# A change to a kernel

A Trainium2 kernel in Tile. Each change is traced through the code before it is run; then its result is given, and at the end why.

## The inputs

From the reference program:

~~~python
D_MODEL = 1024
BATCH = 1
SEQ = 256
DEPTH = 2
EPS = 1e-6
D_FF = -(-8 * D_MODEL // (3 * 256)) * 256
POOL_WINDOWS = (2, 4, 8, 16)
POOL_WIDTH = D_MODEL // 2
POOL_GROUP = POOL_WIDTH // len(POOL_WINDOWS)
HGRN_HEADS = 4
HGRN_DK = 128
HGRN_DV = (D_MODEL // 2) // HGRN_HEADS
HGRN_CHUNK = 64
HGRN_KW = HGRN_HEADS * HGRN_DK
HGRN_VW = HGRN_HEADS * HGRN_DV
HYB_IN = POOL_WIDTH + 2 * HGRN_KW + 2 * HGRN_VW
HYB_OUT = POOL_WIDTH + HGRN_VW
DIL_GROUPS = ((128, 1), (512, 4), (2048, 16))
ATT_HEADS_PER_GROUP = 8
ATT_HEAD_DIM = 64
ATT_GROUP_WIDTH = ATT_HEADS_PER_GROUP * ATT_HEAD_DIM
N_ATT_HEADS = len(DIL_GROUPS) * ATT_HEADS_PER_GROUP
ATT_QKV = 3 * len(DIL_GROUPS) * ATT_GROUP_WIDTH
ATT_OUT = ATT_GROUP_WIDTH
REL_BUCKETS = 32
REL_MAX_DIST = 2048
N_HYB = (DEPTH + 1) // 2
N_ATT = DEPTH // 2
D_MIX = D_MODEL
FOX_HEADS = 8
FOX_HEAD_DIM = 64
FOX_WIDTH = FOX_HEADS * FOX_HEAD_DIM
Q_BLOCK = 128
S5_WIDTH = D_MIX - FOX_WIDTH
S5_GROUP = 16
S5_STATE = 64
def setup_inputs(seed=0):
    out = dict(first_inputs(seed))
    for name, value in second_inputs(seed + 1).items():
        if name != "x":
            out[name + "_2"] = value
    return out
def setup_inputs(seed=0):
    import zlib
    import numpy as np
    out = dict(_drawn_inputs(seed))
    spreads = {}
    factors = {'s5_a_re_2': 64.0,
     's5_a_im_2': 33.464,
     's5_log_dt_2': 41.136,
     's5_b_re_2': 40.496,
     's5_b_im_2': 38.424,
     's5_c_re_2': 51.176,
     's5_c_im_2': 43.112,
     's5_b_glu_2': 52.529,
     'mlstm_conv_b_2': 27.375,
     'mlstm_i_bias_2': 36.987,
     'moe_b_group_2': 22.079,
     'moe_b_expert_2': 26.955}
    for name, (base, spread) in spreads.items():
        noise = np.random.default_rng([zlib.crc32(name.encode()), seed]).standard_normal(out[name].shape)
        drawn = base * np.exp(spread * noise) if base else spread * noise
        out[name] = jnp.asarray(drawn.astype(out[name].dtype))
    for name, factor in factors.items():
        out[name] = (out[name] * factor).astype(out[name].dtype)
    return out
~~~

## The kernel

This version passes the check below. Parts that the changes do not touch are left out, as marked.

~~~python
import math
from contextlib import ExitStack
import numpy as np
import concourse.bass as bass
import concourse.tile as tile
from concourse import mybir
F32 = mybir.dt.float32
F32R = mybir.dt.float32r
BF = mybir.dt.bfloat16
U32 = mybir.dt.uint32
I32 = mybir.dt.int32
AF = mybir.ActivationFunctionType
# ... lines 13 to 16 left out
D = 1024
# ... lines 18 to 23 left out
UNIT = 1024
# ... lines 25 to 37 left out
def cols(v):
# ... lines 39 to 95 left out
def pack(inputs):
    I = {k: _f32(v) for k, v in inputs.items()}
# ... lines 98 to 149 left out
    for i, n in enumerate(("re", "im")):
# ... lines 151 to 157 left out
    o["s5_b"] = B.transpose(1, 3, 2, 0, 4).reshape(4, 128, UNIT)
    o["s5_c"] = C.transpose(2, 0, 1, 3)
    o["s5_d"] = cols(I["s5_d_2"][0].reshape(512))
    o["s5_glu"] = form_b(I["s5_w_glu_2"][0])
    o["s5_bg"] = cols(I["s5_b_glu_2"][0])
# ... lines 163 to 184 left out
    m = np.empty((2, 16, 6, 128, UNIT), np.float32)
# ... lines 186 to 190 left out
    o["moe_w"] = m.reshape(32, 6, 128, UNIT)
    o.update(constants())
    return {k: _f32(v) for k, v in o.items()}
class K:
    def __init__(self, tc, a, out, ctx):
        self.tc, self.nc, self.a, self.out = tc, tc.nc, a, out
        nc = self.nc
        E = ctx.enter_context
        self.con = E(tc.tile_pool(name="con", bufs=1))
        self.rawp = E(tc.tile_pool(name="raw", bufs=6))
        self.spl = E(tc.tile_pool(name="spl", bufs=5))
        self.res = E(tc.tile_pool(name="res", bufs=1))
        self.sm = E(tc.tile_pool(name="sm", bufs=2))
        self.tmp = E(tc.tile_pool(name="tmp", bufs=2))
        self.po = E(tc.tile_pool(name="po", bufs=4, space=PSUM))
# ... lines 206 to 215 left out
        self.ident = cm[:, 0:128]
        self.cmask = cm[:, 128:384]
        self.triu = cm[:, 384:640]
        self.onesr = self.con.tile([128, 128], F32R, name="ones")
        self.ones = self.onesr.bitcast(F32)
        one = self.sm.tile([128, 128], F32, tag="adab", name="one")
# ... lines 222 to 225 left out
        self.sel40 = self.con.tile([128, 47], F32, name="sel40")
        nc.vector.memset(self.f40, 0.0)
        nc.gpsimd.memset(self.sel40, 0.0)
        for p in (7, 39):
            nc.gpsimd.memset(self.sel40[:, p:p + 1], 1.0)
        nc.vector.tensor_copy(self.e40, self.f40[:, 0:8])
        for p in (0, 32):
            nc.vector.tensor_copy(self.e40[p:p + 8, :], self.ident[p:p + 8, p:p + 8])
        self.x = [self.res.tile([128, D], F32, name=f"x{t}") for t in range(2)]
# ... lines 235 to 237 left out
        st = ExitStack()
# ... lines 239 to 241 left out
    def nm(self, s):
        self.n += 1
        return f"{s}_{self.n}"
    def raw(self, name, i):
        t = self.rawp.tile([128, UNIT], F32, tag="raw", name=self.nm("raw"))
# ... lines 247 to 264 left out
    AHEAD = 2
    EARLY = 3
    POOLED = (("hyb_out", 1), ("hyb_uv", 2))
    def prepare(self):
        nc = self.nc
        name, i = self.plan.pop(0)
        r = self.raw(name, i)
        pool = self.xtra.get(name, self.spl)
        hi = pool.tile([128, UNIT], F32R, tag="whi", name=self.nm("whi"))
        lo = pool.tile([128, UNIT], F32R, tag="wlo", name=self.nm("wlo"))
        if (name, i) in self.early:
            nc.scalar.copy(hi, r)
            nc.gpsimd.tensor_tensor(lo, r, hi.bitcast(F32), op=ALU.subtract)
        else:
            with self.later():
                nc.scalar.copy(hi, r)
                nc.vector.tensor_tensor(lo, r, hi.bitcast(F32), op=ALU.subtract)
        self.ready.append(((name, i), hi, lo))
    def split(self, name, i):
        while self.plan and len(self.ready) <= self.AHEAD:
            self.prepare()
        key, hi, lo = self.ready.pop(0)
        assert key == (name, i), (key, name, i)
        self.tick()
        return hi, lo
    @staticmethod
# ... lines 291 to 297 stand in the diff
            o = [[("ffn_in", l * 44 + 2 * j), ("ffn_in", l * 44 + 2 * j + 1), ("ffn_out", l * 22 + j - 1)] for j in R(22)]
            return o[0][:2] + sum(o[1:], []) + [("ffn_out", l * 22 + 21)]
        if st == 2:
            return [("att_v", i) for i in R(12)] + [("att_qk", i) for i in R(24)] + [("att_out", i) for i in R(4)]
        if st == 4:
            return ([("ev_u", i) for i in R(4)] + [("ev_v", i) for i in R(4)] + [("ev_qk", i) for i in R(6)]
                    + [("ev_out", i) for i in R(K.EV0)] + [("ev_qk", i) for i in R(6, 8)] + [("ev_out", i) for i in R(K.EV0, K.EV1)] + [("s5_glu", i) for i in R(2)]
                    + [("ev_out", i) for i in R(K.EV1, 8)])
        if st == 6:
            return ([("od_v", i) for i in R(4)] + [("od_qk", i) for i in R(16)] + [("od_v", i) for i in R(4, 8)] + [("od_o", i) for i in R(8)]
                    + [("od_out", i) for i in R(8)])
        return []
    def split_act(self, hi, lo, src, eng=None):
        nc = self.nc
        nc.scalar.copy(hi, src)
        (eng or nc.vector).tensor_tensor(lo, src, hi.bitcast(F32), op=ALU.subtract)
    def psw(self, name="pw"):
        return self.pw.tile([128, 512], F32, tag="w", name=self.nm(name))
    def pso(self, name="po"):
        return self.po.tile([128, 512], F32, tag="o", name=self.nm(name))
    def proj_b(self, act, name, u0, nk, ps, first=False):
        nc = self.nc
        hi, lo = act
        if first:
            ws = [self.split(name, u0 + kk) for kk in range(nk)]
            for t in range(2):
                ts = slice(t * 128, t * 128 + 128)
                for k in range(nk * 2):
                    wh, wl = ws[k // 2]
                    c = slice(k % 2 * 512, k % 2 * 512 + 512)
                    nc.tensor.matmul(ps[t], hi[:, k, ts], wh[:, c], start=(k == 0), stop=False)
                    nc.tensor.matmul(ps[t], hi[:, k, ts], wl[:, c], start=False, stop=False)
                    nc.tensor.matmul(ps[t], lo[:, k, ts], wh[:, c], start=False, stop=(k == nk * 2 - 1))
            return
        for kk in range(nk):
            wh, wl = self.split(name, u0 + kk)
            for k2 in range(2):
                k = kk * 2 + k2
                first = (k == 0)
                last = (k == nk * 2 - 1)
                c = slice(k2 * 512, k2 * 512 + 512)
                for t in range(2):
                    ts = slice(t * 128, t * 128 + 128)
                    nc.tensor.matmul(ps[t], hi[:, k, ts], wh[:, c], start=first, stop=False)
                    nc.tensor.matmul(ps[t], hi[:, k, ts], wl[:, c], start=False, stop=False)
                    nc.tensor.matmul(ps[t], lo[:, k, ts], wh[:, c], start=False, stop=last)
    def proj_a(self, act, name, u, o):
        nc = self.nc
        hi, lo = act
        wh, wl = self.split(name, u)
        for k in range(8):
            c = slice(k * 128, k * 128 + 128)
            nc.tensor.matmul(o, wh[:, c], hi[:, k, :], start=(k == 0), stop=False)
            nc.tensor.matmul(o, wh[:, c], lo[:, k, :], start=False, stop=False)
            nc.tensor.matmul(o, wl[:, c], hi[:, k, :], start=False, stop=(k == 7))
    def proj_a2(self, act, name, u, ps=None):
        if ps is None:
            ps = self.psw("pa")
        for n in range(2):
            self.proj_a(act, name, u + n, ps[:, n * 256:(n + 1) * 256])
        return ps
    def small_w(self, wname):
        nc = self.nc
        w = self.rawp.tile([128, 256], F32, tag="raw", name=self.nm("swr"))
        nc.sync.dma_start(out=w.rearrange("p (k n) -> p k n", k=8), in_=self.a[wname])
        wh = self.spl.tile([128, 256], F32R, tag="whi", name=self.nm("swh"))
        wl = self.spl.tile([128, 256], F32R, tag="wlo", name=self.nm("swl"))
        self.split_act(wh, wl, w)
        return wh, wl
    def small_a(self, act, w, nm_):
        nc = self.nc
        hi, lo = act
        wh, wl = w
        ps = self.psw(nm_)
        o = ps[:32, :256]
        for k in range(8):
            c = slice(k * 32, k * 32 + 32)
            nc.tensor.matmul(o, wh[:, c], hi[:, k, :], start=(k == 0), stop=False)
            nc.tensor.matmul(o, wh[:, c], lo[:, k, :], start=False, stop=False)
            nc.tensor.matmul(o, wl[:, c], hi[:, k, :], start=False, stop=(k == 7))
        return o
    def act_tiles(self):
        hi = self.res.tile([128, 8, 256], F32R, tag="hTh", name=self.nm("hTh"))
        lo = self.res.tile([128, 8, 256], F32R, tag="hTl", name=self.nm("hTl"))
        return hi, lo
    def rows40(self, src):
        V = self.nc.vector
        s = self.sm.tile([40, 128], F32R, tag="s8", name=self.nm("s8"))
        V.tensor_copy(s, src)
        V.tensor_tensor(self.f40[32:40, :], src[32:40, :], s[32:40, :].bitcast(F32), op=ALU.subtract)
        V.tensor_copy(s[32:40, :], self.f40[32:40, :])
        return s
    def first_norm(self, i):
        nc = self.nc
        act = self.act_tiles()
        m = self.mods[i]
        pts, dgs = [], []
        for t in range(2):
            r = self.rms_of(self.halves(self.x[t]))
            dg = self.tmp.tile([128, 128], F32, tag="diag", name=self.nm("diag"))
            nc.vector.tensor_scalar(dg, self.ident, r, None, op0=ALU.mult)
            dgs.append(dg)
        for _ in self.modulation(i, (0,), True):
            pass
        for t in range(2):
            x, dg = self.x[t], dgs[t]
            u = self.tmp.tile([128, D], F32, tag="big", name=self.nm("xa"), bufs=2)
            for q in range(2):
                c = slice(q * 512, q * 512 + 512)
                nc.gpsimd.tensor_tensor(u[:, c], x[:, c], m[1][:, c], op=ALU.mult)
                ps = self.pso("tf")
                pts.append(ps)
                for k in range(4):
                    nc.tensor.matmul(ps[:, k * 128:(k + 1) * 128], u[:, (q * 4 + k) * 128:(q * 4 + k + 1) * 128], dg,
                                     start=(k == 0), stop=False, skip_group_check=True)
        if i == 0:
            self.gate_bounds()
        for _ in range(self.AHEAD + 1):
            self.prepare()
        for t in range(2):
            for q in range(2):
# ... lines 419 to 424 stand in the diff
    def evac_feat(self, act, t, q, ps):
        nc = self.nc
        hi, lo = act
        v = ps.rearrange("p (k t) -> p k t", k=4)
        ks = slice(q * 4, q * 4 + 4)
        ts = slice(t * 128, (t + 1) * 128)
        ai = nc.scalar.copy(hi[:, ks, ts], v)
        vi = nc.vector.tensor_tensor(lo[:, ks, ts], v, hi[:, ks, ts].bitcast(F32), op=ALU.subtract)
        self.tail["act"], self.tail["dve"] = ai, vi
    def feat(self, act, t, src, r, s8):
        nc = self.nc
        if r is not None:
            dg = self.tmp.tile([128, 128], F32, tag="diag", name=self.nm("diag"))
            nc.vector.tensor_scalar(dg, self.ident, r, None, op0=ALU.mult)
        for q in range(2):
            ps = self.psw("tf")
            if r is not None:
                nc.tensor.matmul(ps, s8, self.shift_of(q), start=True, stop=False)
            for kk in range(4):
                k = q * 4 + kk
                o = ps[:, kk * 128:(kk + 1) * 128]
                if r is None:
                    nc.tensor.transpose(o, src[:, k * 128:(k + 1) * 128], self.ident)
                else:
                    nc.tensor.matmul(o, src[:, k * 128:(k + 1) * 128], dg, start=False, stop=(kk == 3))
            self.evac_feat(act, t, q, ps)
    SEED = float(0x5F3759DF - 2 ** 31)
    RS = 1024.0 / 27.0
    def rsqrt(self, v):
        V = self.nc.vector
        n = v.shape[-1]
        t = self.sm.tile([128, n], F32, tag=f"rs_s{n}", name=self.nm("rss"), bufs=4)
        y = self.sm.tile([128, n], F32, tag=f"rs_r{n}", name=self.nm("rsr"), bufs=4)
# ... lines 458 to 466 left out
        V.scalar_tensor_tensor(y, t, 5.0, y, op0=ALU.add, op1=ALU.mult)
# ... lines 468 to 470 left out
    def rstd_of(self, ss, mul, eps):
        n = ss.shape[-1]
        v = self.sm.tile([128, n], F32, tag=f"rs_v{n}", name=self.nm("rsv"), bufs=4)
        self.nc.vector.tensor_scalar(v, ss, self.RS ** 2 * mul, self.RS ** 2 * eps, op0=ALU.mult, op1=ALU.add)
        return self.rsqrt(v)
    SQ = RS / D ** 0.5
    def rms_of(self, halves):
        nc = self.nc
        ss = self.sm.tile([128, 2], F32, tag="ss2", name=self.nm("ss2"), bufs=4)
        sq = self.tmp.tile([128, D], BF, tag="sq", name=self.nm("sq"), bufs=1)
        for n in range(2):
            nc.scalar.activation(sq[:, n * 512:(n + 1) * 512], halves[n], AF.Square, scale=self.SQ,
                                 accum_out=ss[:, n:n + 1])
        v = self.sm.tile([128, 1], F32, tag="rs_v1", name=self.nm("rsv"), bufs=4)
        nc.vector.scalar_tensor_tensor(v, ss[:, 0:1], self.RS ** 2 * EPS, ss[:, 1:2], op0=ALU.add, op1=ALU.add)
        return self.rsqrt(v)
    def halves(self, x):
        return [x[:, 0:512], x[:, 512:1024]]
    def join(self, ps, i, nxt):
        nc = self.nc
        act = self.act_tiles()
        gp = self.mods[i][2]
        for t in range(2):
            x = self.x[t]
            u = self.tmp.tile([128, D], F32, tag="big", name=self.nm("pay"), bufs=2)
            r = self.rms_of(ps[t])
# ... lines 497 to 502 left out
            if nxt:
                s8, ab, _ = self.mods[i + 1]
                r = self.rms_of(self.halves(x))
                for n in range(2):
                    c = slice(n * 512, (n + 1) * 512)
                    self.tail["pool"] = nc.gpsimd.tensor_tensor(u[:, c], x[:, c], ab[:, c], op=ALU.mult)
                self.feat(act, t, u, r, s8)
# ... lines 510 to 513 left out
    def mod_setup(self):
# ... lines 515 to 518 left out
        self.cs = self.con.tile([128, 8], F32, name="cs")
        nc.scalar.activation(self.cs, c, AF.Silu)
    TWO = ((2, 1), (2, 2), (3, 1), (3, 2))
    MIX = {0: (1, 3, 5), 1: (1, 3, 5, 7)}
    def modulation(self, i, blocks=(1, 0, 2), both=False):
        nc = self.nc
        V = nc.vector
        m = self.mods.setdefault(i, [None, None, None])
        for b in blocks:
            mix = both and b in self.MIX
            unit = self.ones if b else self.sel40
            if b:
                tag, src = (("ab", "npre"), ("gp", "npost"))[b - 1]
                g = self.res.tile([128, D], F32, tag=tag, name=self.nm(tag))
                nc.sync.dma_start(out=g, in_=self.a[src][i:i + 1, :].to_broadcast([128, D]))
            bias = self.sm.tile([64, 512], F32, tag="adab", name=self.nm("adab"))
            for n in range(2):
                nc.sync.dma_start(out=bias[32 * n:32 * n + 1, :],
                                  in_=self.a["ada_b"][i:i + 1, b * D + n * 512:b * D + n * 512 + 512])
            acc = (self.res.tile([128, D], F32, tag="yh", name=self.nm("modp")) if both and b == 0 else
                   self.tmp.tile([128, D], F32, tag="modp", name=self.nm("modp"), bufs=1))
            pb = None
            def banks():
                return [self.psw("modb") for _ in range(2 if b else 1)]
            def add(w, col, first, last):
                if b:
                    for n in range(2):
                        nc.tensor.matmul(pb[n], col, w[:, n * 512:n * 512 + 512], start=first, stop=last,
                                         skip_group_check=True)
                else:
                    for c in range(8):
                        nc.tensor.matmul(pb[0][0:40, 0:128], col[:, 7 - c:47 - c], w[:, c * 128:(c + 1) * 128],
                                         start=(first and c == 0), stop=(last and c == 7), skip_group_check=True)
            if mix:
                pb = banks()
                if b == 0:
                    scs = self.tmp.tile([128, 8, 47], F32, tag="sq", name=self.nm("scs"), bufs=1)
                    for k in self.MIX[0]:
                        nc.gpsimd.tensor_scalar(scs[:, k], unit, self.cs[:, k:k + 1], None, op0=ALU.mult)
            for k in range(8):
                w = self.raw("ada_w", i * 24 + b * 8 + k)
                if mix and k in self.MIX[b]:
                    if b:
                        cb = self.tmp.tile([128, 128], F32, tag="diag", name=self.nm("cbc"))
                        nc.gpsimd.tensor_scalar(cb, unit, self.cs[:, k:k + 1], None, op0=ALU.mult)
                    else:
                        cb = scs[:, k]
                    add(w, cb, k == self.MIX[b][0], False)
                elif k:
                    V.scalar_tensor_tensor(acc, w, self.cs[:, k:k + 1], acc, op0=ALU.mult, op1=ALU.add)
# ... lines 569 to 572 left out
                if k in (2, 4):
                    n = k // 2 - 1
                    o = acc[32 * n:32 * n + 1, n * 512:n * 512 + 512]
                    V.tensor_tensor(o, o, bias[32 * n:32 * n + 1, :], op=ALU.add)
                if k < 7:
                    yield
            if not mix:
                pb = banks()
            if b and not mix and (i, b) in self.TWO:
                for n in range(2):
                    c = slice(n * 512, n * 512 + 512)
                    h = self.tmp.tile([128, 512], F32R, tag="sq", name=self.nm("modh"), bufs=1)
                    l = self.sm.tile([128, 512], F32R, tag="adab", name=self.nm("modl"))
                    nc.scalar.copy(h, acc[:, c])
                    V.tensor_tensor(l, acc[:, c], h.bitcast(F32), op=ALU.subtract)
                    nc.tensor.matmul(pb[n], self.onesr, h, start=True, stop=False)
                    nc.tensor.matmul(pb[n], self.onesr, l, start=False, stop=True)
            else:
                add(acc, unit, not mix, True)
            if b == 0:
                m[0] = self.rows40(pb[0][0:40, 0:128])
            else:
                for n in range(2):
                    c = slice(n * 512, n * 512 + 512)
                    if b == 1:
                        V.scalar_tensor_tensor(g[:, c], pb[n], 1.0, g[:, c], op0=ALU.add, op1=ALU.mult)
                    else:
                        V.tensor_tensor(g[:, c], g[:, c], pb[n], op=ALU.mult)
                m[b] = g
            yield
    def ffn(self, act, l, hook=None):
        nc = self.nc
        ps = [[self.pso("fo") for n in range(2)] for t in range(2)]
        with self.tc.tile_pool(name=f"ff{l}", bufs=2) as P, self.tc.tile_pool(name=f"fx{l}", bufs=3) as X:
            def hidden(p):
                hh = P.tile([128, 256], F32R, tag="fhh", name=self.nm("fhh"), bufs=self.HOLD + 1)
                hl = P.tile([128, 256], F32R, tag="fhl", name=self.nm("fhl"), bufs=self.HOLD + 1)
                s = P.tile([128, 256], F32, tag="fs", name=self.nm("fs"))
# ... lines 611 to 623 left out
            for t in range(2):
                ts = slice(t * 128, t * 128 + 128)
                s = P.tile([128, 256], F32, tag="fs", name=self.nm("fs"))
# ... lines 627 to 630 left out
                for j in range(2):
                    o = pt[:, j * 128:j * 128 + 128]
                    nc.tensor.transpose(o, h[:, j * 128:j * 128 + 128], self.ident)
                    self.split_act(hs[j][0][:, ts], hs[j][1][:, ts], o)
            late = []
            for j in range(22):
                if 2 <= j:
                    hs.append(None)
                    p = self.proj_a2(act, "ffn_in", l * 44 + j * 2)
                    self.down(ps, hs[j - 1], "ffn_out", l * 22 + j - 1, False, False, late if j > 22 - self.HOLD else None)
                    hs[j] = hidden(p)
                elif j == 0:
# ... lines 643 to 649 left out
    def down(self, ps, act, name, u, first, last, late=None):
        nc = self.nc
        hh, hl = act
        wh, wl = self.split(name, u)
        def part(t):
            ts = slice(t * 128, t * 128 + 128)
            for n in range(2):
                c = slice(n * 512, n * 512 + 512)
                nc.tensor.matmul(ps[t][n], hh[:, ts], wh[:, c], start=first, stop=False)
                nc.tensor.matmul(ps[t][n], hh[:, ts], wl[:, c], start=False, stop=False)
            for n in range(2):
                c = slice(n * 512, n * 512 + 512)
                nc.tensor.matmul(ps[t][n], hl[:, ts], wh[:, c], start=False, stop=last)
# ... lines 663 to 665 left out
        else:
            late.append(part)
# ... lines 668 to 671 left out
    def acc_tiles(self):
        return [[self.pso("acc") for n in range(2)] for t in range(2)]
    def out_proj(self, ps, yact, name, ks, nk, hold=HOLD):
        yh, yl = yact
        late = []
        for k in ks:
            self.down(ps, (yh[:, k, :], yl[:, k, :]), name, k, k == 0, k == nk - 1,
                      late if k >= nk - hold else None)
        self.run_late(late)
    def y_tiles(self):
        yh = self.res.tile([128, 8, 256], F32R, tag="yh", name=self.nm("yh"))
        yl = self.res.tile([128, 8, 256], F32R, tag="yl", name=self.nm("yl"))
        return yh, yl
    def gate_bounds(self):
        nc = self.nc
        lb0 = self.con.tile([128, 4], F32, name="hlb0")
        nc.sync.dma_start(out=lb0, in_=self.a["hgrn_lb"])
        ghc = self.con.tile([128, 1], F32, name="hgc")
        nc.sync.dma_start(out=ghc, in_=self.a["hgrn_g"])
        lt = self.con.tile([128, 6, 4], F32, name="hlt")
        nc.vector.tensor_tensor(lt[:, 0], lb0, lb0, op=ALU.subtract)
        nc.scalar.activation(lt[:, 1], lt[:, 0], AF.Exp)
        nc.vector.reciprocal(lt[:, 2], lt[:, 1])
        nc.vector.tensor_tensor(lt[:, 3], lt[:, 1], lt[:, 2], op=ALU.mult)
        nc.vector.tensor_tensor(lt[:, 4], lt[:, 3], lt[:, 3], op=ALU.subtract)
        lb = self.con.tile([128, 4], F32, name="hlb")
        nc.vector.tensor_scalar(lb, lt[:, 4], 0.0, None, op0=ALU.max)
        omlb = self.con.tile([128, 4], F32, name="homlb")
        nc.vector.tensor_scalar(omlb, lb, -1.0, 1.0, op0=ALU.mult, op1=ALU.add)
        llb = self.con.tile([128, 4], F32, name="hllb")
        nc.vector.tensor_scalar(lt[:, 0], lb, 2.0 ** -60, None, op0=ALU.max)
        nc.scalar.activation(llb, lt[:, 0], AF.Ln)
        nc.vector.tensor_scalar(lt[:, 1], lb, 0.0, NEG, op0=ALU.is_le, op1=ALU.mult)
        nc.vector.tensor_tensor(llb, llb, lt[:, 1], op=ALU.add)
        lom = self.con.tile([128, 4], F32, name="hlom")
        nc.vector.tensor_scalar(lt[:, 2], omlb, 2.0 ** -60, None, op0=ALU.max)
        nc.scalar.activation(lom, lt[:, 2], AF.Ln)
        self.hg = ghc, omlb, llb, lom
    def hybrid(self, act):
        nc, tc, a = self.nc, self.tc, self.a
        with tc.tile_pool(name="hy", bufs=1) as P:
            yact = self.y_tiles()
            yh, yl = yact
            kT = P.tile([128, 4, 256], F32, name="hkT")
            lfT = P.tile([128, 4, 256], F32, name="hlfT", tag="b4_0")
# ... lines 717 to 723 stand in the diff
                nc.sync.dma_start(out=Mr, in_=a["c_lvl"][:, i0:i1, :])
                nc.vector.tensor_copy(M[:, i0:i1, :], Mr)
            lmask = P.tile([128, 8, 128], F32, name="hlm")
            nc.sync.dma_start(out=lmask, in_=a["c_lmask"])
            ghc, omlb, llb, lom = self.hg
            t1 = P.tile([128, 1024], F32, name="ht", tag="ht")
            b = P.tile([128, 1024], F32, name="htb", tag="hAA")
            t2 = lfT.rearrange("p h t -> p (h t)")
            us = [slice(0, 512), slice(512, 1024)]
            hs = [slice(h * 256, h * 256 + 256) for h in range(4)]
            for u in range(2):
                nc.scalar.activation(t1[:, us[u]], zs[u], AF.Abs)
            nc.scalar.activation(t1, t1, AF.Exp, scale=-1.0)
            nc.scalar.activation(t1, t1, AF.Ln, bias=1.0)
            for u in range(2):
                nc.vector.scalar_tensor_tensor(t2[:, us[u]], zs[u], 0.0, t1[:, us[u]], op0=ALU.min, op1=ALU.subtract)
                nc.vector.tensor_tensor(t1[:, us[u]], t2[:, us[u]], zs[u], op=ALU.subtract)
            nc.scalar.activation(t1, t1, AF.Exp)
            for h, c in enumerate(hs):
                nc.vector.tensor_scalar(kT[:, h, :], t1[:, c], omlb[:, h:h + 1], None, op0=ALU.mult)
            for h, c in enumerate(hs):
                nc.vector.tensor_scalar(b[:, c], t2[:, c], lom[:, h:h + 1], None, op0=ALU.add)
                nc.vector.tensor_scalar(t1[:, c], b[:, c], llb[:, h:h + 1], None, op0=ALU.subtract)
# ... lines 747 to 749 left out
            nc.scalar.activation(t1, t1, AF.Ln, bias=1.0)
            for u in range(2):
                nc.vector.tensor_tensor(t2[:, us[u]], b[:, us[u]], t1[:, us[u]], op=ALU.add)
                for t in range(2):
                    pt = self.psw("hlt")
                    for h in range(2):
                        nc.tensor.transpose(pt[:, h * 128:(h + 1) * 128], lfT[:, u * 2 + h, t * 128:(t + 1) * 128], self.ident)
                    c = slice(u * 256, u * 256 + 256)
                    nc.scalar.copy(lfh[:, t, c], pt[:, 0:256])
                    nc.vector.tensor_tensor(lfl[:, t, c], pt[:, 0:256], lfh[:, t, c].bitcast(F32), op=ALU.subtract)
            for u in range(2):
                p = self.proj_a2(act, "hyb_fq", 4 + 2 * u, self.pso("hq"))
# ... lines 762 to 766 left out
            def levels(t, g, hp):
# ... lines 768 to 780 left out
                for li in range(4):
# ... lines 782 to 796 left out
                    mk = lmask[:, lv - 1:lv, :].to_broadcast([128, 2, 128])
# ... lines 798 to 801 left out
                if g == 1:
# ... lines 803 to 806 left out
                    nc.vector.copy_predicated(A[t][:, hv], lmask[:, 7:8, :].to_broadcast([128, 2, 128]).bitcast(U32),
# ... lines 808 to 814 left out
            nc.scalar.copy(AX_.rearrange("p h t -> p (h t)"), pa)
# ... lines 816 to 819 left out
            pu = [self.pso("hu"), self.pso("hu")]
            self.proj_b(act, "hyb_uv", 0, 4, pu)
            for t in range(2):
                nc.scalar.copy(u_[:, t, :], pu[t])
            v = P.tile([128, 2, 512], F32, name="hv")
            pv = [self.pso("hv"), self.pso("hv")]
            self.proj_b(act, "hyb_uv", 4, 4, pv)
            for t in range(2):
                nc.scalar.copy(v[:, t, :], pv[t])
            pb = P.tile([128, 4, 3, 128], F32, name="hpb")
            nc.sync.dma_start(out=pb, in_=a["c_pool"])
# ... lines 831 to 834 left out
            for g in range(4):
                gs = slice(g * 128, (g + 1) * 128)
                pd = self.psw("hd")
                nc.tensor.matmul(pd[:, 0:256], u_[:, 0, gs], pb[:, g, 0:2, :], start=True, stop=False)
                nc.tensor.matmul(pd[:, 128:256], u_[:, 1, gs], pb[:, g, 2, :], start=False, stop=True)
                d = P.tile([128, 256], F32, tag="hd", name=self.nm("hdd"))
                nc.scalar.copy(d, pd[:, 0:256])
# ... lines 842 to 845 left out
                self.split_act(yh[:, g, :], yl[:, g, :], y)
            sg = P.tile([128, 4, 256], F32, name="hsg", tag="b4_2")
            for u in range(2):
                p = self.proj_a2(act, "hyb_g", 2 * u, self.pso("hg"))
# ... lines 850 to 852 left out
            for t in range(2):
# ... lines 854 to 862 left out
                sq = self.tmp.tile([128, D], BF, tag="sq", name=self.nm("sq"), bufs=1)
                for h in range(4):
                    hs = slice(h * 128, (h + 1) * 128)
                    nc.scalar.activation(sq[:, hs], po[:, hs], AF.Square, accum_out=ssq[:, t, h:h + 1])
                r = self.rstd_of(ssq[:, t, :], 1.0 / 128, EPS)
                pt = self.psw("hot")
                for h in range(4):
                    hs = slice(h * 128, (h + 1) * 128)
                    dg = self.tmp.tile([128, 128], F32, tag="diag", name=self.nm("diag"))
# ... lines 872 to 878 left out
            acc = self.acc_tiles()
# ... lines 880 to 890 left out
        ps = self.psw("arb")
# ... lines 892 to 896 left out
    def dilated(self, act):
        nc, tc, a = self.nc, self.tc, self.a
        with tc.tile_pool(name="at", bufs=1) as P:
            yact = self.y_tiles()
            yh, yl = yact
# ... lines 902 to 909 left out
            bias = {0: load_bias(0)}
# ... lines 911 to 919 left out
            acc = None
            for pr in range(4):
# ... lines 922 to 932 left out
                def weights(hh, t):
                    W = 128 * (t + 1)
# ... lines 935 to 972 left out
                scs = {}
# ... lines 974 to 987 left out
            acc = self.acc_tiles()
# ... lines 989 to 992 left out
        gr = self.res.tile([128, D], F32, tag="gp", name=self.nm("lngr"))
        br = self.res.tile([128, D], F32, tag="ab", name=self.nm("lnbr"))
# ... lines 995 to 1000 left out
    def gate_setup(self, l, norm):
        nc = self.nc
        V = nc.vector
        w = self.sm.tile([128, 8, 32], F32, tag="gwt", name=self.nm("gwt"), bufs=1)
        nc.sync.dma_start(out=w, in_=self.a["moe_gw"][l])
        g = self.sm.tile([128, 2, 20], F32, tag="gsb", name=self.nm("gsb"), bufs=1)
        nc.sync.dma_start(out=g[:, 1], in_=self.a["moe_gb"][l:l + 1, :].to_broadcast([128, 20]))
        if norm:
            c = self.sm.tile([128, 2, 8], F32, tag="gbc", name=self.nm("gbc"), bufs=1)
            nc.sync.dma_start(out=c, in_=self.a["ln_c"][2 * l])
            pb = self.psw("gb")
            wc = self.sm.tile([128, 8, 32], F32, tag="adab", name=self.nm("gwc"))
            s = self.sm.tile([128, 2, 20], F32, tag="s8", name=self.nm("gws"))
# ... lines 1014 to 1021 left out
    def gate_logits(self, lg, t, z, first=None):
# ... lines 1023 to 1041 left out
    def logits(self):
        return self.sm.tile([128, 2, 20], F32, tag="glg", name=self.nm("glg"), bufs=1)
    def ln_gate(self, ps, cols_):
        nc = self.nc
        gr, br = cols_
        V = nc.vector
        lg = self.logits()
        gs = self.gate[1]
        st = []
        for t in range(2):
            x = self.x[t]
            z = self.tmp.tile([128, D], F32, tag="big", name=self.nm("lnz"), bufs=2)
# ... lines 1054 to 1061 left out
            sq = self.tmp.tile([128, D], BF, tag="sq", name=self.nm("sq"), bufs=1)
# ... lines 1063 to 1083 left out
    def operand(self, t, after=None):
# ... lines 1085 to 1108 left out
    def ln(self, ps, cols_, last=False):
        nc = self.nc
        gr, br = cols_
        V = nc.vector
        act = None if last else self.act_tiles()
        halves = [slice(0, 512), slice(512, 1024)]
        st = []
        for t in range(2):
            x = self.x[t]
            z = self.tmp.tile([128, D], F32, tag="big", name=self.nm("lnz"), bufs=2)
# ... lines 1119 to 1125 left out
            sq = self.tmp.tile([128, D], BF, tag="sq", name=self.nm("sq"), bufs=1)
# ... lines 1127 to 1154 left out
    def s5_tables(self, P):
# ... lines 1156 to 1159 left out
        are, aim = pr[:, 0], pr[:, 1]
# ... lines 1161 to 1174 left out
        cs = P.tile([128, 2, 16], F32, name="s5cs")
# ... lines 1176 to 1194 left out
        v.tensor_tensor(den, are, are, op=ALU.mult)
# ... lines 1196 to 1208 left out
        for q in range(4):
            js = slice(q * 4, q * 4 + 4)
            E = P.tile([128, 4, 2, 256], F32, tag="s5E", name=self.nm("s5E"), bufs=2)
# ... lines 1212 to 1239 left out
        c0 = self.rawp.tile([128, 2, 16, 32], F32, tag="raw", name=self.nm("raw"))
# ... lines 1241 to 1253 left out
    def even(self, act):
        nc, tc, a = self.nc, self.tc, self.a
        with tc.tile_pool(name="ev", bufs=1) as P:
            yact = self.y_tiles()
            yh, yl = yact
# ... lines 1259 to 1276 left out
            ncT = self.tmp.tile([40, 384], F32R, tag="sq", name="enc", bufs=1)
# ... lines 1278 to 1288 left out
            def state_space(jj):
                bt = self.rawp.tile([128, 4, 2, 128], F32, tag="raw", name=self.nm("raw"))
# ... lines 1291 to 1293 left out
                    tb = self.rawp.tile([128, 2, 2, 256], F32, tag="raw", name=self.nm("raw"))
# ... lines 1295 to 1297 left out
                for q in range(4):
# ... lines 1299 to 1301 left out
                    pb = self.psw("eb")
# ... lines 1303 to 1305 left out
                    m = self.tmp.tile([128, 2, 2, 256], F32, tag="big", name=self.nm("em"), bufs=2)
# ... lines 1307 to 1328 left out
            kz = [self.sm.tile([128, 2, 256], F32, tag="adab", name=f"ekz{i}") for i in range(2)]
            for z in kz:
                nc.gpsimd.memset(z, 0.0)
            def fox(pr, bank):
# ... lines 1333 to 1339 left out
                for hh in range(2):
# ... lines 1341 to 1347 left out
                    for t in range(2):
                        W = 128 * (t + 1)
# ... lines 1350 to 1377 left out
            v = self.tmp.tile([128, 2, 512], F32, tag="modp", name="ev_", bufs=1)
# ... lines 1379 to 1384 left out
            acc = self.acc_tiles()
# ... lines 1386 to 1390 left out
            wl = [self.split("s5_glu", kk) for kk in range(2)]
            pgs = [self.psw("eg") for _ in range(2)]
            for n in range(4):
                o = pgs[n // 2][:, (n % 2) * 256:(n % 2) * 256 + 256]
                for k in range(4):
                    wh, wlo = wl[k // 2]
# ... lines 1397 to 1421 left out
        nc.scalar.activation(w, w, AF.Ln, bias=1.0)
        nc.vector.scalar_tensor_tensor(lf, z, 0.0, w, op0=ALU.min, op1=ALU.subtract)
        return pt
    def mlstm(self, act):
        nc, tc, a = self.nc, self.tc, self.a
        with tc.tile_pool(name="ml", bufs=1) as P:
            yact = self.y_tiles()
            yh, yl = yact
# ... lines 1430 to 1441 left out
            lfi = self.sm.tile([128, 2, 2, 40], F32, tag="adab", name="mlfi")
# ... lines 1443 to 1453 left out
            fgc = self.tmp.tile([40, 4, 256], F32, tag="modp", name="mfgc", bufs=1)
# ... lines 1455 to 1459 left out
            Gs = self.tmp.tile([40, 256], F32R, tag="sq", name="mGs", bufs=1)
# ... lines 1461 to 1477 left out
                qk = self.sm.tile([128, 2, 256], F32, tag="adab", name=self.nm("mqk"))
# ... lines 1479 to 1486 left out
            def scores(hd):
# ... lines 1488 to 1491 left out
                for t in range(2):
                    W = 128 * (t + 1)
                    ts = slice(t * 128, (t + 1) * 128)
                    cs = slice(128 * t, 128 * t + W)
# ... lines 1496 to 1518 left out
                sy = self.tmp.tile([128, 2, 2, 256], F32, tag="big", name=self.nm("msy"), bufs=2)
# ... lines 1520 to 1530 left out
            acc = self.acc_tiles()
# ... lines 1532 to 1614 left out
    def moe(self, lg, l):
        nc, tc, a = self.nc, self.tc, self.a
        V = nc.vector
        acc = self.acc_tiles()
        with tc.tile_pool(name=f"moe{l}", bufs=1) as P:
# ... lines 1620 to 1720 left out
            def scaled(y, cw):
                yh = P.tile([128, 1024], F32R, tag="yh", name=self.nm("yh"), bufs=1)
                yl = P.tile([128, 1024], F32R, tag="yl", name=self.nm("yl"), bufs=1)
# ... lines 1724 to 1728 left out
            def scatter(oT, ys, first, last):
                yh, yl = ys
# ... lines 1731 to 1736 left out
            def front(b):
# ... lines 1738 to 1743 left out
                cs = T([128, 16])
                V.tensor_tensor_scan(cs, self.ones[:, 0:16], has, 0.0, ALU.mult, ALU.add)
                sel = T([128, 16])
                V.scalar_tensor_tensor(sel, cs, 1.0, has, op0=ALU.is_equal, op1=ALU.mult)
# ... lines 1748 to 1755 left out
                for i in range(6):
                    t = tile_of("raw" if b else "pre" if i < self.MP[l] else "mw")
                    nc.sync.dma_start(out=t, in_=a["moe_w"][bass.ds(e, 1), i].rearrange("o p n -> (o p) n"))
                    w.append(t)
                r1 = T([128, 1])
                V.scalar_tensor_tensor(sc, sel, 1.0, rem, op0=ALU.mult, op1=ALU.mult, accum_out=r1)
                pb = T([128, 2])
                cb = T([128, 2])
                for t in range(2):
                    V.scalar_tensor_tensor(sc, sel, 1.0, pos[:, t, :], op0=ALU.mult, op1=ALU.mult,
                                           accum_out=pb[:, t:t + 1])
                    V.scalar_tensor_tensor(sc, sel, 1.0, comb[:, t, :], op0=ALU.mult, op1=ALU.mult,
                                           accum_out=cb[:, t:t + 1])
                V.scalar_tensor_tensor(pb, r1.to_broadcast([128, 2]), -64.0, pb, op0=ALU.mult, op1=ALU.add)
                V.tensor_tensor(rem, rem, sel, op=ALU.subtract)
                oh = T([128, 2, 2, 64], F32R)
                oc = T([128, 2, 2, 64])
                for t in range(2):
                    V.tensor_tensor(oh[:, t], io[:, None, :].to_broadcast([128, 2, 64]),
                                    pb[:, t:t + 1, None].to_broadcast([128, 2, 64]), op=ALU.is_equal)
                    V.tensor_scalar(oc[:, t], oh[:, t].bitcast(F32), cb[:, t:t + 1], None, op0=ALU.mult)
                xg = tile_of("yh" if b else "raw")
                for n in range(2):
# ... lines 1779 to 1784 left out
                    nc.scalar.copy(xg[:, c], ps)
                own = "" if b else "0"
                xb = tile_of("yl" if b else "mw" if self.MP[l] < self.MW else "pre").rearrange("p (k t) -> p k t", k=8)
                for q in range(2):
                    ps = self.psw("xt")
                    for kk in range(4):
                        k_ = q * 4 + kk
                        nc.tensor.transpose(ps[:, kk * 128:kk * 128 + 128], xg[:, k_ * 128:(k_ + 1) * 128], self.ident)
# ... lines 1793 to 1816 left out
            for p in range(8):
# ... lines 1818 to 1821 left out
                for c0, c1 in parts:
                    G = self.psw("mg")[:, 0:c1 - c0]
                    if ws is None:
                        ws = []
                        for i in range(4):
                            ws.append([get(2 * p + h, i) for h in range(2)])
# ... lines 1828 to 1834 left out
                    Gs.append(G)
# ... lines 1836 to 1846 left out
                for f in range(2):
                    ws.append([get(2 * p + h, 4 + f) for h in range(2)])
# ... lines 1849 to 1856 left out
                if p == 6:
                    first = front(0)
            scatter(*late)
            if l == 0 and self.hi > 6:
                self.plan = self.plan_of(6)
                while len(self.ready) <= self.AHEAD:
                    self.prepare()
            n = nc.values_load(tot[0:1, 0:1], min_val=0, max_val=7)
            def more(b):
                with tc.If(n > b):
                    w, xb, (oT, cw) = first if b == 0 else front(b)
                    rest(w, xb, oT, cw)
                    if b < 6:
                        more(b + 1)
            more(0)
        return acc
    def run(self, lo=0, hi=8):
        nc, tc = self.nc, self.tc
        act = None
        self.plan = [u for st in range(lo, min(hi, 5)) for u in self.plan_of(st)]
        self.xtra = {}
        self.early = {u for st in range(lo, 7) for u in self.plan_of(st)[:self.EARLY]}
        self.early |= {(n, i) for n, d in self.POOLED for i in range(0, 44, d)}
        if lo == 6:
            self.plan = self.plan_of(6)
        self.hi = hi
        def hook(P):
            self.s5_tables(P)
# ... lines 1885 to 1891 stand in the diff
                hook(P)
        late = ExitStack()
        for st in range(lo, hi):
            if st in (4, 6) or st > 4 and st == lo:
                late.close()
                self.pre_pool = late.enter_context(tc.tile_pool(name=f"pre{st}", bufs=1))
                self.pre = []
            if st < 4:
                self.bg.append(self.modulation(st, (2,)))
# ... lines 1901 to 1907 stand in the diff
                elif st == 2:
                    ps = self.dilated(act)
                else:
                    ps = self.ffn(act, st // 2, hook if st == 1 else None)
                self.drain()
                act = self.join(ps, st, st < 3 and st + 1 < hi)
            else:
                if act is None:
                    act = self.raw_logits((st - 5) // 2) if st % 2 else self.raw_feat()
                if st % 2:
                    ps = self.moe(act, (st - 5) // 2)
                    c = self.ln_setup(st - 4)
                else:
                    c = self.ln_setup(st - 4)
                    ps = self.even(act) if st == 4 else self.mlstm(act)
                act = self.ln(ps, c, last=(st == 7)) if st % 2 else self.ln_gate(ps, c)
        late.close()
        if hi < 8:
            for t in range(2):
                nc.sync.dma_start(out=self.out[t * 128:(t + 1) * 128, :], in_=self.x[t])
    def raw_feat(self):
        nc = self.nc
        act = self.act_tiles()
# ... lines 1931 to 1933 left out
def build(tc, aps, out, lo=0, hi=8):
    with ExitStack() as ctx:
        k = K(tc, aps, out, ctx)
        k.dram = ctx.enter_context(tc.tile_pool(name="dr", bufs=1, space=DRAM))
        k.run(lo, hi)
def kernel(**inputs):
# ... lines 1940 to 1945 left out
    out = nc.dram_tensor("out_0", (S, D), F32, kind="ExternalOutput").ap()
# ... lines 1947 to 1949 left out
    return r.results[0]["out_0"].reshape(1, S, D)
~~~

## The check

Each version is built for the chip and then run in the instruction-level simulator with its race detector on. The run must end, and the outputs must be finite and agree with the reference within bounds. A version can fail by a data race, a semaphore race, a deadlock, NaN or inf, wrong values, a read of memory that it has not written, or a refusal by the build. The simulator fills memory that was never written with NaN and refuses most reads of bytes that still belong to an earlier tile. Tile gives a tile its slot at its first write; tiles of one tag take their slots in the order in which the code first writes them, while other ready work may be reordered; a deadlock over slots is found when the kernel is built. The race detector takes semaphore waits and drains, with what follows from them, as order. Queue order serves between TensorE's matmuls and transposes, except in the row-tile case below; on another engine it does not order a compute instruction's write after an earlier compute instruction's read, whatever the distance. It also counts as data races, when nothing orders them, two engines on one PSUM bank and 32-partition quadrant, reads included; two matmuls from different row tiles of one tiling mode into one bank and quadrant; and two Pool instructions in which different Q7 cores both read or both write the same 16 partitions, the cores being counted from each operand's start partition. A wait on an engine's compute instruction covers its earlier compute instructions. Most reads of SBUF or PSUM bytes last written under another tensor's name are refused, padding included.

## Change 1, to the kernel above

~~~diff
--- before.py
+++ after.py
@@ -291,7 +291,7 @@
     def plan_of(st):
         R = range
         if st == 0:
-            return ([("hyb_fq", i) for i in R(8)] + [("hyb_uv", i) for i in R(8)] + [("hyb_g", i) for i in R(4)]
+            return ([("hyb_fq", i) for i in R(4, 8)] + [("hyb_uv", i) for i in R(8)] + [("hyb_g", i) for i in R(4)]
                     + [("hyb_out", i) for i in R(8)])
         if st in (1, 3):
             l = st // 2
@@ -419,6 +419,103 @@
                 ps = pts[t * 2 + q]
                 nc.tensor.matmul(ps, m[0], self.shift_of(q), start=False, stop=True, skip_group_check=True)
                 self.evac_feat(act, t, q, ps)
+        return act
+    MIXH = {1: (), 0: ()}
+    def first_half(self):
+        nc = self.nc
+        V = nc.vector
+        act = self.act_tiles()
+        hi, lo = act
+        halves = [slice(0, 512), slice(512, 1024)]
+        g = self.res.tile([128, D], F32, tag="ab", name="ab0")
+        nc.sync.dma_start(out=g, in_=self.a["npre"][0:1, :].to_broadcast([128, D]))
+        bias = []
+        for b in range(2):
+            bias.append(self.sm.tile([64, 512], F32, tag="adab", name=self.nm("adab")))
+            for n, c in enumerate(halves):
+                nc.sync.dma_start(out=bias[b][32 * n:32 * n + 1, :],
+                                  in_=self.a["ada_b"][0:1, b * D + n * 512:b * D + n * 512 + 512])
+        dgs = []
+        for t in range(2):
+            r = self.rms_of(self.halves(self.x[t]))
+            dg = self.tmp.tile([128, 128], F32, tag="diag", name=self.nm("diag"))
+            V.tensor_scalar(dg, self.ident, r, None, op0=ALU.mult)
+            dgs.append(dg)
+        cols = [self.tmp.tile([128, 8, 47], F32, tag="sq", name="scs", bufs=1),
+                self.res.tile([128, 8, 128], F32, tag="yl", name="cbs")]
+        accs = [self.res.tile([128, D], F32, tag="yh", name="modp0"),
+                self.tmp.tile([128, D], F32, tag="modp", name="modp1", bufs=1)]
+        units = [self.sel40, self.ones]
+        for b in (1, 0):
+            for k in self.MIXH[b]:
+                nc.gpsimd.tensor_scalar(cols[b][:, k], units[b], self.cs[:, k:k + 1], None, op0=ALU.mult)
+        us = [self.tmp.tile([128, D], F32, tag="big", name=self.nm("xa"), bufs=2) for t in range(2)]
+        self.zs = [self.pso("hf") for u in range(2)]
+        def pairs(name, u, c):
+            w = self.rawp.tile([128, UNIT], F32, tag="raw", name=self.nm("raw"))
+            nc.sync.dma_start(out=w.rearrange("p (u n) -> p u n", u=2),
+                              in_=self.a[name][u:u + 2, :, c].rearrange("u p n -> p u n"))
+            return w
+        def add(b, pb, w, col, first, last):
+            if b:
+                nc.tensor.matmul(pb, col, w, start=first, stop=last, skip_group_check=True)
+            else:
+                for c in range(4):
+                    nc.tensor.matmul(pb[0:40, 0:128], col[:, 7 - c:47 - c], w[:, c * 128:(c + 1) * 128],
+                                     start=(first and c == 0), stop=(last and c == 3), skip_group_check=True)
+        for q, c in enumerate(halves):
+            pts = []
+            for b in (1, 0):
+                acc = accs[b][:, c]
+                pb = self.psw("modb")
+                n = 0
+                for j in range(4):
+                    w = pairs("ada_w", b * 8 + 2 * j, c)
+                    for i in range(2):
+                        k = 2 * j + i
+                        wk = w[:, halves[i]]
+                        if k in self.MIXH[b]:
+                            add(b, pb, wk, cols[b][:, k], k == self.MIXH[b][0], False)
+                        elif n == 0:
+                            V.tensor_scalar(acc, wk, self.cs[:, k:k + 1], None, op0=ALU.mult)
+                            o = acc[32 * q:32 * q + 1, :]
+                            V.tensor_tensor(o, o, bias[b][32 * q:32 * q + 1, :], op=ALU.add)
+                            n = 1
+                        else:
+                            V.scalar_tensor_tensor(acc, wk, self.cs[:, k:k + 1], acc, op0=ALU.mult, op1=ALU.add)
+                add(b, pb, acc, units[b], not self.MIXH[b], True)
+                if b:
+                    V.scalar_tensor_tensor(g[:, c], pb, 1.0, g[:, c], op0=ALU.add, op1=ALU.mult)
+                    for t in range(2):
+                        nc.gpsimd.tensor_tensor(us[t][:, c], self.x[t][:, c], g[:, c], op=ALU.mult)
+                        ps = self.psw("tf")
+                        pts.append(ps)
+                        for k in range(4):
+                            nc.tensor.matmul(ps[:, k * 128:(k + 1) * 128], us[t][:, (q * 4 + k) * 128:(q * 4 + k + 1) * 128],
+                                             dgs[t], start=(k == 0), stop=False, skip_group_check=True)
+                else:
+                    s8 = self.rows40(pb[0:40, 0:128])
+            fs = [pairs("hyb_fq", 2 * u, c) for u in range(2)]
+            if q:
+                self.gate_bounds()
+                for _ in range(self.AHEAD):
+                    self.prepare()
+            for t in range(2):
+                nc.tensor.matmul(pts[t], s8, self.shift_of(0), start=False, stop=True, skip_group_check=True)
+                self.evac_feat(act, t, q, pts[t])
+            for u in range(2):
+                wh = self.spl.tile([128, UNIT], F32R, tag="whi", name=self.nm("whi"))
+                wl = self.spl.tile([128, UNIT], F32R, tag="wlo", name=self.nm("wlo"))
+                nc.scalar.copy(wh, fs[u])
+                (V if q or u else nc.gpsimd).tensor_tensor(wl, fs[u], wh.bitcast(F32), op=ALU.subtract)
+                for n in range(2):
+                    o = self.zs[u][:, n * 256:n * 256 + 256]
+                    for kk in range(4):
+                        k = q * 4 + kk
+                        wc = slice(n * 512 + kk * 128, n * 512 + kk * 128 + 128)
+                        nc.tensor.matmul(o, wh[:, wc], hi[:, k, :], start=(k + n == 0), stop=False, skip_group_check=True)
+                        nc.tensor.matmul(o, wh[:, wc], lo[:, k, :], start=False, stop=False, skip_group_check=True)
+                        nc.tensor.matmul(o, wl[:, wc], hi[:, k, :], start=False, stop=(k == 7), skip_group_check=True)
         return act
     def shift_of(self, q):
         return self.e40[:, q * 4:q * 4 + 4, None].to_broadcast([40, 4, 128])
@@ -717,7 +814,7 @@
             qT = P.tile([128, 4, 256], F32, name="hqT")
             lfh = P.tile([128, 2, 512], F32R, name="hlfh", tag="b4_1")
             lfl = P.tile([128, 2, 512], F32R, name="hlfl", tag="b4_2")
-            zs = [self.proj_a2(act, "hyb_fq", 2 * u, self.pso("hf")) for u in range(2)]
+            zs = self.zs
             M = P.tile([128, 9, 128], F32R, name="hM")
             for i0, i1 in ((0, 8), (8, 9)):
                 Mr = self.rawp.tile([128, i1 - i0, 128], F32, tag="raw", name=self.nm("raw"))
@@ -1885,7 +1982,7 @@
             self.att_bias(P)
         if lo < 4:
             self.mod_setup()
-            for _ in self.modulation(lo, (1,), True):
+            for _ in () if lo == 0 else self.modulation(lo, (1,), True):
                 pass
         if 1 < lo < 5:
             with tc.tile_pool(name="s5t", bufs=2) as P:
@@ -1901,7 +1998,7 @@
                 if st < 3 and st + 1 < hi:
                     self.bg.append(self.modulation(st + 1, (1, 0)))
                 if act is None:
-                    act = self.first_norm(st)
+                    act = self.first_norm(st) if st else self.first_half()
                 self.every = self.EVERY[st]
                 if st == 0:
                     ps = self.hybrid(act)
~~~

### Trace

1. The hunks in order.
- `plan_of(0)`: `hyb_fq` units 0..7 become 4..7, so four units leave the stage 0 queue.
- `first_half`: new code. It uses `res` tags `ab`, `yh`, `yl` and `act_tiles`; `sm` tags `adab`, `s8`; `tmp` tags `diag`, `sq`, `modp`, `big`; `raw` (6 slots); `whi`/`wlo` (5); two `po` banks for `self.zs`; and `pw` banks for `modb` and `tf`.
- `hybrid`: `zs = self.zs` replaces two `proj_a2` calls.
- `run`: the block 1 modulation is skipped for `lo == 0`, and `first_half` is called when `st` is 0.

2. Queue keys. Does `assert key == (name, i)` still hold? The plan for stage 0 begins 4, 5, 6, 7, then `hyb_uv`. `first_half` calls `prepare` `AHEAD` = 2 times, so `ready` holds 4 and 5. The first `split` in `hybrid` comes from `proj_a2(act, "hyb_fq", 4 + 2 * u, ...)` with u=0. It prepares 6 while `len(ready) <= 2` and pops 4. Then come 5, 6, 7 and `("hyb_uv", 0)`. The keys match. `early` takes `plan_of(0)[:3]` = units 4, 5, 6, so both prepares in `first_half` take the plain branch and do not enter `later()`.

3. Loads through `pairs`. The tile is [128, 1024], viewed as [128, 2, 512], and the source is `[u:u+2, :, c]` turned to p u n, also [128, 2, 512]. For `ada_w`, i=0 in the old index `i * 24 + b * 8 + k` gives `b * 8 + k`. The new `b * 8 + 2 * j` covers k = 2j and 2j+1, and `wk = w[:, halves[i]]` picks unit k. With j=0, k is 0, 1; with j=3, k is 6, 7. The body of `raw` is left out, but `prepare` and `modulation` use its result as a [128, 1024] unit, which agrees with this.

4. Accumulator and bias. At k=0, n=0, so `tensor_scalar(acc, ...)` writes the 512 columns before anything reads them. For q=1, `o` is row 32 and `bias[b][32:33]` was filled by the n=1 DMA. Both inputs start in one quadrant, so the Trainium skill's rule for VectorE inputs that start in different quadrants is not triggered. k=1..7 accumulate. The column sum through `self.ones` then counts the bias once, since it stands in one partition only. Block 1 applies `(pb + 1) * g` on half c, as the old code did.

5. Shift rows: is `shift_of(0)` wrong for q=1? `sel40` has ones in columns 7 and 39. The window `7-c:47-c` puts them at output rows c and 32+c. With c in 0..3, each half's `pb` holds its four chunks in rows 0..3 and 32..35; for q=1 these are features 512..1023, because `acc` is already the second half. `e40[:, 0:4]` selects rows 0..3 and 32..35. Every one of the four matmuls writes 40 full rows, so rows 4..31 and 36..39 hold zero, not unwritten bytes. `start` is set only at c=0 and the other three add. `shift_of(0)` is therefore right for both halves.

6. `rows40` runs twice, once per half. `s8` has two slots in `sm`. `f40[32:40]` is rewritten in the second call after the first call's copy has read it; it is a named tile, so Tile records that dependence and supplies the wait.

7. Feature banks. For each t, `us[t][:, c]` is written on Pool from `x` and `g`, both SBUF. Four matmuls fill 128 columns each, with `start` at k=0 only. The clear covers the bank, so k=1..3 find clear bits and overwrite. The shift matmul then adds over all 512 columns. The column slice `(q*4+k)*128` lies inside half c. `evac_feat(act, t, q, ...)` writes `hi` and `lo` for chunks 4q..4q+3, times 128t..128t+127.

8. `zs` accumulation: do two groups in one bank erase each other? `start=(k + n == 0)` is true only for q=0, n=0, kk=0, for each `u`. The Trainium skill (PSUM) says that such a start clears the bits of the whole bank on the written quadrants, and that a later matmul without it overwrites where the bit is clear. n=1, k=0 writes columns 256..511 for the first time with clear bits, so it overwrites; its `lo` and `wl` partners add. At q=1, k=4..7, `k + n` is never 0, so no partial sum is lost. Matmuls of other banks in between clear only their own banks. M is 128, so all quadrants are covered.

9. `zs` weights. `wc = n*512 + kk*128` addresses unit 2u+n, and the loaded column half is 512q, so together they give column (4q+kk)*128. `proj_a` uses `wh[:, k*128...]` for chunk k, and `proj_a2` puts unit u+n at `n*256`. The three products per chunk are the same. Chunk q=1 reads `hi[:, 4..7, :]` after both t evacuations, and q=0 reads only chunks 0..3.

10. PSUM slots. `po` has 4 banks: `zs` takes two, and the two `hq` banks in `hybrid` make four, as before. The bank count of `pw` is in a line left out. Live at once in one half: two `tf` and one `modb`, as the block 1 `modb` is read into `g` before the `tf` matmuls that depend on it. The old block 1 modulation held two `modb` banks together. At q=1 the new `modb` can take the bank freed by the block 1 `modb` of q=0, and `tf` of q=0 frees after its evacuation, which depends on nothing later. A cycle would need at most two banks in `pw`; `po` uses four of the eight.

11. SBUF slots. `whi` is written in the order fq0, fq1 of q=0, then prepared 4 and 5, then fq0', fq1'. The sixth needs the first released; its last readers are `zs` matmuls of q=0, already earlier on every path. `raw`: each `ada_w` pair is freed by VectorE, and `fs` by copy and subtract. At q=1 the two `fs` and two prepared loads are four of six. `diag` has two slots, both held by `dgs`, with no third request in `first_half`. `big` has two, both `us`. `adab` has two, both `bias`; the earlier `one` has finished. `modp` and `yh` hold one accumulator each.

12. Tiles never written: `scs` (`sq`) and `cbs` (`yl`). Does either block a one-slot tag or get read? `k in self.MIXH[b]` is always false, and `add(b, pb, acc, units[b], not self.MIXH[b], True)` passes `units`. A slot is given at first write, so neither takes one. Their sizes, 1504 and 4096 bytes, fit under tags already sized at 2048 (`sq`) and 8192 (`yl`). No space is added.

13. Dtypes and engines. `wl` for q=0, u=0 is subtracted on Pool with SBUF operands only. The F32R tiles are written by copy or subtract before the matmuls. `ones` against `acc` is F32 on both sides, as in `add` of the old code.

14. Missing state. `mods[0]` is not filled by `first_half`, and `m[0]`, `m[1]` of stage 0 were read only in `first_norm`. `join` reads `mods[0][2]`, created by `modulation(st, (2,))` through `setdefault`, and `drain` ends it. `gate_bounds` is called once, at q=1, before `hybrid` reads `self.hg`. `for _ in () if lo == 0 else ...` parses as a conditional iterable.

15. Background work. Four fewer `split` calls give four fewer ticks, and `self.drain()` runs the remainder. The next `ab` tile waits for the last Pool read of `ab0`, which is already past.

16. Weighing. No fault was found. The riskiest access is the n=1 half of the `zs` bank, written without `start`; `start=(k + n == 0)` closes it, with n=0 issued first. What is left uncertain is the handling of the two never-written tiles and the bank count of `pw`. The forecast is a pass.

Verdict before the run: it passes the check (chance of passing: 84 in 100).

### Result

The version passed the check.

## Why change 1 passed

A near version deadlocked:

~~~text
DeadlockException: Deadlock detected!
Tile sq_6_126 (needed by I-127, InstActivation from kernel.py::579) is waiting for a slot of tag 'sq' of pool 'tmp' (bufs=1); all of that tag's slots are held by scs_115.
Tile raw_44_308 (needed by I-309, InstDMACopy from kernel.py::456) is waiting for a slot of tag 'raw' of pool 'raw' (bufs=6); all of that tag's slots are held by raw_29_194, raw_30_202, raw_31_209, raw_41_295, raw_42_300, raw_43_304.
Tile ab_182_1102 (needed by I-1103, InstDMACopy from kernel.py::630) is waiting for a slot of tag 'ab' of pool 'res' (bufs=1); all of that tag's slots are held by ab0_107.
[cut]
~~~

From that version to this one:

~~~diff
--- before.py
+++ after.py
@@ -421,5 +421,5 @@
                 self.evac_feat(act, t, q, ps)
         return act
-    MIXH = {1: (1, 3, 5), 0: (1, 3, 5)}
+    MIXH = {1: (), 0: ()}
     def first_half(self):
         nc = self.nc
@@ -436,4 +436,10 @@
                 nc.sync.dma_start(out=bias[b][32 * n:32 * n + 1, :],
                                   in_=self.a["ada_b"][0:1, b * D + n * 512:b * D + n * 512 + 512])
+        dgs = []
+        for t in range(2):
+            r = self.rms_of(self.halves(self.x[t]))
+            dg = self.tmp.tile([128, 128], F32, tag="diag", name=self.nm("diag"))
+            V.tensor_scalar(dg, self.ident, r, None, op0=ALU.mult)
+            dgs.append(dg)
         cols = [self.tmp.tile([128, 8, 47], F32, tag="sq", name="scs", bufs=1),
                 self.res.tile([128, 8, 128], F32, tag="yl", name="cbs")]
@@ -444,10 +450,4 @@
             for k in self.MIXH[b]:
                 nc.gpsimd.tensor_scalar(cols[b][:, k], units[b], self.cs[:, k:k + 1], None, op0=ALU.mult)
-        dgs = []
-        for t in range(2):
-            r = self.rms_of(self.halves(self.x[t]))
-            dg = self.tmp.tile([128, 128], F32, tag="diag", name=self.nm("diag"))
-            V.tensor_scalar(dg, self.ident, r, None, op0=ALU.mult)
-            dgs.append(dg)
         us = [self.tmp.tile([128, D], F32, tag="big", name=self.nm("xa"), bufs=2) for t in range(2)]
         self.zs = [self.pso("hf") for u in range(2)]
@@ -514,5 +514,5 @@
                         k = q * 4 + kk
                         wc = slice(n * 512 + kk * 128, n * 512 + kk * 128 + 128)
-                        nc.tensor.matmul(o, wh[:, wc], hi[:, k, :], start=(k == 0), stop=False, skip_group_check=True)
+                        nc.tensor.matmul(o, wh[:, wc], hi[:, k, :], start=(k + n == 0), stop=False, skip_group_check=True)
                         nc.tensor.matmul(o, wh[:, wc], lo[:, k, :], start=False, stop=False, skip_group_check=True)
                         nc.tensor.matmul(o, wl[:, wc], hi[:, k, :], start=False, stop=(k == 7), skip_group_check=True)
~~~

The easiest place to break was the one-slot tag `sq` of `tmp`, shared by `scs` and the `sq` tile of `rms_of`. The near version filled `scs` on Pool before the `dgs` loop. The message names this: `sq_6_126`, needed by an InstActivation (the Square), waits for `scs_115`.

The rest of the cycle is read from the code. `scs` is still read by the block 0 matmuls of q=1. Those follow q=0's `tf` matmuls, which need `dgs`, hence `rms_of`, hence the `sq` slot. The full `raw` slots and the wait for `ab0_107` fit as consequences.

Here the `dgs` loop stands before the tiles of `cols`, and `MIXH = {1: (), 0: ()}` leaves `scs` without a first write, so it takes no slot. Either edit alone would likely break this edge; neither was run alone. The deciding rule, slot at first write in code order, comes from the statement of the check.

The fourth edit guards another risk. With `start=(k == 0)`, n=1 would clear the bits of n=0 in the same bank, and q=1 would overwrite n=0's partial sum, by the PSUM skill page. The deadlock came first, so that is not run. `start=(k + n == 0)` prevents it.

On a chip. No chip run of this version is shown, and a pass in the simulator leaves that open.

The trace in hindsight. Steps 8 and 12 decided it: the single bank clear, and "A slot is given at first write, so neither takes one". The recounts hold: 8 × 47 × 4 = 1504 bytes, 8 × 128 × 4 = 4096, six `whi` writes against five slots, three `pw` banks live at once.

Step 11 lists slots without the two `sq` tiles of `rms_of`, so the order of `dgs` against `scs` was never examined. Step 16 ranked the `zs` bank first; the near run shows that the `sq` slot was at least as exposed.

Step 10 rested on the left-out bank count of `pw`, step 3 on the left-out body of `raw`, and step 14's "read only in `first_norm`" partly on left-out lines. The pass settles the `pw` doubt and that never-written tiles do no harm in this build.

To carry over. When a precomputed operand shares a one-slot tag with a scratch tile, compare the order of their first writes with the operand's last read, and check that nothing which that read waits for needs a scratch tile first written after the operand. Where two column groups in one PSUM bank, on the same quadrants, stay open across an outer loop, only the first matmul issued there may carry `start`.
